# A change to a kernel

A Trainium2 kernel in raw Bass. Each change is traced through the code before it is run; then its result is given, and at the end why.

## The inputs

From the reference program:

~~~python
D_MODEL = 1024
BATCH = 1
SEQ = 256
DEPTH = 1
RET_HEADS = 8
RET_HEAD_DIM = 64
RET_WIDTH = RET_HEADS * RET_HEAD_DIM
RET_CHUNK = 128
MLA_HEADS = 8
MLA_NOPE_DIM = 64
MLA_ROPE_DIM = 32
MLA_V_DIM = 64
MLA_Q_RANK = 256
MLA_KV_RANK = 128
MLA_WIDTH = MLA_HEADS * MLA_V_DIM
MIX_WIDTH = RET_WIDTH + MLA_WIDTH
IN_WIDTH = 4 * RET_WIDTH + MLA_Q_RANK + MLA_KV_RANK + MLA_ROPE_DIM
D_FF = 2816
CONV_WIDTH = 3
Q_BLOCK = 128
ROPE_BASE = 10000.0
EPS = 1e-6
DEPTH_2 = 2
GRID_W = 64
CTX_LEN = 256
LN_EPS = 1e-5
HEAD_DIM = 64
N_HEADS_A = D_MODEL // (2 * HEAD_DIM)
V_DIM = 2 * HEAD_DIM
QK_W = N_HEADS_A * 2 * HEAD_DIM
V_W = N_HEADS_A * V_DIM
ATTN_OUT = V_W
ATTN_SCALE = HEAD_DIM ** -0.5
ROPE_AXIS_PAIRS = HEAD_DIM // 4
CHUNK = 128
SGU_GROUPS = 4
SGU_W = D_MODEL // 2
SGU_GC = SGU_W // SGU_GROUPS
AB_IN = 2 * QK_W + V_W + 2 * SGU_W
AB_OUT = ATTN_OUT + SGU_W
AB_SPLITS = [QK_W, 2 * QK_W, 2 * QK_W + V_W, 2 * QK_W + V_W + SGU_W]
POOL_WINDOWS = (2, 4, 8, 16)
P_HEADS = 8
def setup_inputs(seed=0):
    out = dict(first_inputs(seed))
    for name, value in second_inputs(seed + 1).items():
        if name != "x":
            out[name + "_2"] = value
    return out
def setup_inputs(seed=0):
    import zlib
    import numpy as np
    out = dict(_drawn_inputs(seed))
    spreads = {}
    factors = {'ret_gn_w': 21.324,
     'mla_q_norm_w': 8.0,
     'mla_kv_norm_w': 7.782,
     'ffn_norm_w': 3.328,
     'conv_b': 14.672,
     'ada_b_2': 2.952,
     'diff_lam_2': 5.43,
     'diff_norm_g_2': 21.4,
     'sgu_ln_g_2': 23.136,
     'sgu_ln_b_2': 47.829,
     'sgu_b_2': 7.76,
     'pool_scale_2': 4.804}
    for name, (base, spread) in spreads.items():
        noise = np.random.default_rng([zlib.crc32(name.encode()), seed]).standard_normal(out[name].shape)
        drawn = base * np.exp(spread * noise) if base else spread * noise
        out[name] = __import__('jax').numpy.asarray(drawn.astype(out[name].dtype))
    for name, factor in factors.items():
        out[name] = (out[name] * factor).astype(out[name].dtype)
    return out
~~~

## The kernel

This version passes the check below. Parts that the changes do not touch are left out, as marked.

~~~python
import math
import numpy as np
import concourse.bass as bass
from concourse import mybir
F32 = mybir.dt.float32
F32R = mybir.dt.float32r
F16 = mybir.dt.float16
U32 = mybir.dt.uint32
I32 = mybir.dt.int32
ALU = mybir.AluOpType
ACT = mybir.ActivationFunctionType
AX = mybir.AxisListType.X
# ... lines 13 to 28 left out
    at = 0
# ... lines 30 to 36 left out
T_IN, T_UQ, T_UKV, T_WO, T_UP, T_DN, T_AB, T_ABO = 0, 8, 10, 23, 31, 75, 97, 129
T_PEER = (141, 431)
T_PIN, T_PG, T_PO, T_END = 413, 421, 423, 703
STAGE = ([(T_IN, "in"), (T_UQ, "lat"), (T_UKV + 1, "in"), (T_WO, "wo"), (T_UP, "up"), (T_DN, "dn"), (T_AB, "ab"), (T_ABO, "abo"),
          (T_PEER[0], "peer0"), (T_PIN, "pool"), (T_PEER[1], "peer1")])
# ... lines 42 to 45 left out
def in_tile(i, p):
    return T_IN + 4 * i + p + (3 if i >= 2 else 0)
# ... lines 48 to 63 left out
    def mark(self, *events, by=1):
        self.n += by
        for e in events:
            self.when[e] = self.n
        return self.sem, by
    def at(self, event):
        return self.sem, self.when[event] if self.strict else self.when.get(event, 1)
    def now(self):
        return self.sem, max(self.n, 1)
class Tally:
    def _nothing(self, *a, **k):
        return self
    matmul = transpose = activation = tensor_tensor = tensor_scalar = scalar_tensor_tensor = _nothing
    tensor_copy = tensor_reduce = reciprocal = bn_stats = bn_aggr = max = max_index = match_replace = _nothing
    memset = iota = affine_select = dma_start = indirect_dma_start = wait_ge = then_inc = _nothing
ADA_TASK = [(l, qn) for l in range(2) for qn in range(6)]
ADA_FRONT, ADA_LAST = 5, 11
def ada_plan():
# ... lines 82 to 96 stand in the diff
ADA_PLAN = ada_plan()
def ada_two(i):
    return i < 2
def ada_half(i):
    return 0 if ada_two(i) else i % 2
def ada_reads(i):
    return i - 1 if i < 3 else 1 if i == 3 else i - 2
FOLD_BANK = ((1,), (7,), (7, 3), (1,), (1,), (0, 1), (0,), (0,), (0, 1), (6,), (6,), (0, 1))
FOLD_AT = (0, 0, 0, 0, 0, 0, 0, 0, 0, 0, 256, 0)
SC_AFTER = {11: ((0, 0), (0, 4), (1, 0), (1, 4)), 15: ((0, 8), (1, 8), (0, 12), (1, 12))}
U_BANK = (1, 4, 6)
def lo_on_dve(n):
    return not any(T + 16 <= n < T + 80 and n % 2 == T % 2 for T in T_PEER)
def bc(ap, shape):
    return ap.to_broadcast(shape)
class Plan:
    def __init__(self, nc, A, out):
# ... lines 114 to 135 left out
        self.psum = nc.alloc_psum_tensor("psum", [128, 8, 512], F32)
# ... lines 137 to 161 left out
        self.cT = a("cT", 33960, [128, 2, 3, 256], F32R)
# ... lines 163 to 193 left out
        self.S = a("S", 0, [128, 128, 256])
# ... lines 195 to 220 left out
        for key, at in (("abo", 30720), ("peer0", 2048), ("pool", 13312), ("peer1", 2048)):
# ... lines 222 to 231 left out
        self.mu, self.vr, self.mx, self.rsu = s(16), s(16), s(16), s(16)
# ... lines 233 to 291 left out
    def weight_tiles(self):
# ... lines 293 to 301 left out
        src += [A["ab_in"][4 * c + p] for c in AB_CHUNK for p in range(4)]
        src += [A["ab_out"][6 * c + p] for c in range(2) for p in ABO_TILE]
        for l in range(2):
            if l:
                src += [A["pool_in"][n] for n in range(8)]
                src += [A["pool_grp"][n] for n in range(2)]
                src += [A["pool_out"][n] for n in range(8)]
            src += [A["peer_wq"][l, n] for n in range(16)]
            src += [A["peer_u"][l, n] for n in range(128)]
# ... lines 311 to 316 stand in the diff
    return f(p[0]), f(p[1])
def half(v, tb, c):
    return v[:, tb, c * 512:(c + 1) * 512]
def mm3_both(q, b, l, r, start, stop):
    if not stop:
        q.matmul(b[:, :].rearrange("p (z t) -> p z t", z=2), l[0], r, start=start, stop=False)
        return q.matmul(b[:, 0:256], l[1], r[:, 0], start=False, stop=False)
    q.matmul(b[:, 0:256], l[1], r[:, 0], start=False, stop=False)
# ... lines 325 to 332 left out
def pe_fold(q, P, slot):
    for kind, i in ADA_PLAN.get(slot, []):
# ... lines 335 to 342 left out
        if i == 0:
            q.wait_ge(*P.stage("wo")[2].at(("x1", 0, 1)))
        elif i in (9, 10):
            q.wait_ge(*P.stage("peer0")[2].at(("y", 1, 0)))
        if i in (2, 3):
            q.wait_ge(*P.stage("up")[2].at(("conv", 21)))
# ... lines 349 to 361 left out
    return (P.ada_act if ADA_TASK[i][1] in (2, 5) else P.ada_dve).at(("fold", i))
# ... lines 363 to 420 left out
        for tb in range(2):
# ... lines 422 to 424 left out
def pe_latents(q, P):
    iact = P.stage("in")[1]
    pe = P.stage("lat")[0]
    for tb in range(2):
        q.wait_ge(*iact.at(("ev", 0, tb)))
        for k in range(3):
            o = k % 2 * 256 + tb * 128
            t = q.transpose(P.ps[4 + k // 2][:, o:o + 128], P.P5[:, tb, 2048 + k * 128:2176 + k * 128], P.ident[:, :])
            if tb and k:
                t.then_inc(*pe.mark(("cT", k // 2)))
def pe_up_latents(q, P):
    pe, act, dve = P.stage("lat")
    for k in range(2):
        sl = pe_take(q, P, T_UQ + k)
        q.wait_ge(*dve.at(("cT", 2 * k)))
        for i, (lo, hi) in enumerate(((0, 480), (480, 768))):
            for tb in range(2):
                t = mm3(q, P.ps[4 + 2 * i + tb][:, 0:hi - lo],
                        cut(both(P.cT), lambda v: v[:, k, tb * 128:(tb + 1) * 128]), cut(sl, lambda v: v[:, lo:hi]),
                        k == 0, k == 1)
                if k or (i and tb):
                    t.then_inc(*pe.mark(("mq", i, tb), *([("used", T_UQ + k)] if i and tb else [])))
    sl = pe_take(q, P, T_UKV)
    for c in range(2):
        for tb in range(2):
            q.wait_ge(*act.at(("mq", c, tb)))
            t = mm3(q, P.ps[4 + 2 * c + tb][:, :], cut(both(P.cT), lambda v: v[:, 2, tb * 128:(tb + 1) * 128]),
                    cut(sl, lambda v: v[:, c * 512:(c + 1) * 512]), True, True)
            t.then_inc(*pe.mark(("mk", c, tb), *([("used", T_UKV)] if c and tb else [])))
# ... lines 454 to 520 left out
        for tb in range(2):
# ... lines 522 to 552 left out
def pe_mla_out(q, P):
    mdve = P.stage("mla")[2]
    pe = P.stage("wo")[0]
# ... lines 556 to 563 left out
def pe_turns(q, P, pe, banks, src, first, slot=None):
    for tb in range(2):
        if tb and slot:
            pe_fold(q, P, slot)
# ... lines 568 to 578 left out
    (1, p, (tb,)) for tb in range(2) for p in range(1, 4)]
def pe_wo(q, P):
    iact = P.stage("in")[1]
    rdve = P.stage("ret")[2]
    pe, act, dve = P.stage("wo")
    for j, halves in [(j, (0, 1)) for j in range(6)] + [(j, (tb,)) for tb in range(2) for j in (6, 7)]:
        c, p = WO_TILE[j]
        n = T_WO + j
# ... lines 587 to 589 left out
        for ks in range(2):
# ... lines 591 to 594 left out
            for tb in halves:
                if k == 4:
                    q.wait_ge(*(rdve.at(("mask", 6 + tb)) if c else iact.at(("ev", 4, tb))))
# ... lines 598 to 601 left out
def pe_ret_out(q, P):
    rdve = P.stage("ret")[2]
    pe = P.stage("wo")[0]
    for g in range(2):
        q.wait_ge(*rdve.at(("mix", g)))
# ... lines 607 to 611 left out
def pe_up(q, P):
    wpe, wact, wdve = P.stage("wo")
    pe, act, dve = P.stage("up")
    pe_turns(q, P, pe, (2, 3, 6, 7),
             lambda k, tb: (P.hn[:, tb, k * 128:(k + 1) * 128], (dve if k // 4 else act).at(("hn", tb, k // 4))),
             [wdve.at(("lo", k)) for k in (1, 3, 5, 7)], ("wo_end",))
    for f in range(22):
        b = P.ps[f % 4]
        for part in range(2):
            n = T_UP + 2 * f + part
            sl = pe_take(q, P, n)
            if part == 0:
# ... lines 624 to 627 left out
            for k in range(8):
                if f == 0 and part == 0:
                    q.wait_ge(*dve.at(("lo", k)))
                t = mm3(q, b[:, part * 256:part * 256 + 256], cut(sl, lambda v: v[:, k * 128:(k + 1) * 128]),
                        cut(both(P.hT), lambda v: v[:, k, :]), k == 0, k == 7)
            t.then_inc(*pe.mark(("used", n)))
            pe_fold(q, P, ("up", 2 * f + part))
DN_BANK = (4, 5, 6, 0)
def pe_down(q, P):
    udve = P.stage("up")[2]
    pe, act, dve = P.stage("dn")
    for k, halves in [(k, (0, 1)) for k in range(19)] + [(k, (tb,)) for tb in range(2) for k in range(19, 22)]:
        n = T_DN + k
        sl = pe_take(q, P, n)
        q.wait_ge(*udve.at(("aT", k)))
        for tb in halves:
# ... lines 644 to 650 left out
        if k < 19:
            pe_fold(q, P, ("dn", k))
def pe_ab(q, P):
    dpe, dact, ddve = P.stage("dn")
    pe, act, dve = P.stage("ab")
    pe_turns(q, P, pe, (4, 5, 6, 7),
             lambda k, tb: (P.xr[:, tb, k * 128:(k + 1) * 128], (ddve if k // 4 else dact).at(("xn", tb, k // 4))),
             (ddve.at(("x2", 0, 0)), ddve.at(("x2", 0, 1)), ddve.at(("x2", 1, 0)), fold_out(P, 2)), ("dn_end",))
    for i, c in enumerate(AB_CHUNK):
        ctx = 2 <= c < 6
        for p in range(4):
            n = T_AB + 4 * i + p
# ... lines 663 to 681 left out
def ab_bank(P, i, z, tb):
# ... lines 683 to 686 left out
    if z == 0:
        return fold_out(P, 4) if tb else P.stage("dn")[2].at(("x2", 1, 1))
    return fold_out(P, 2) if tb else P.stage("up")[2].at(("conv", 18))
# ... lines 690 to 714 left out
        h, tb = n // 2, n % 2
# ... lines 716 to 773 left out
    for tb in range(2):
# ... lines 775 to 798 left out
    for tb in range(2):
        for j in range(3, 6):
            tile(1, j, (tb,))
def pe_pool(q, P):
    vpe, vact, vdve = P.stage("peer0")
    pe, act, dve = P.stage("pool")
    pe_turns(q, P, pe, (0, 1, 2, 3),
             lambda k, tb: (P.xr[:, tb, k * 128:(k + 1) * 128], ln_out(vact, vdve, tb, k // 4)),
             (fold_out(P, 8), fold_out(P, 8), vdve.at(("us", 63)), vdve.at("gates1")), ("v_end",))
# ... lines 808 to 833 left out
        elif k in (4, 6):
            q.wait_ge(*dve.at(("mTf", (k - 4) // 2)))
        for tb in range(2):
# ... lines 837 to 872 left out
def act_hi(q, P, n):
    while P.hi_next <= min(n, T_END - 1):
        m = P.hi_next
        P.hi_next += 1
        w = P.src[m].shape[1]
        if m == 0:
            for z in range(2):
                c = slice(512 * z, 512 * z + 512)
                q.wait_ge(*P.line(f"first{z}_loaded").at("first"))
                q.activation(P.spl[:, 0, c], P.ring[:, 0, c], ACT.Copy).then_inc(
                    *P.hi.mark(("first", z), *([0] if z else [])))
            continue
        q.wait_ge(*P.ld[m % SLOTS].at(m))
        if m >= SLOTS:
            q.wait_ge(*P.used(m - SLOTS))
        q.activation(P.spl[:, m % SLOTS, 0:w], P.ring[:, m % SLOTS, 0:w], ACT.Copy).then_inc(*P.hi.mark(m))
def act_gates(q, P, slot):
    for kind, i in ADA_PLAN.get(slot, []):
# ... lines 891 to 904 left out
def act_row(q, P, name, dst, r, w=1024):
# ... lines 906 to 915 left out
def act_ready_sqrt(q, P, i):
    q.wait_ge(*P.set_dve.at("eps"))
    q.activation(P.none[:, i:i + 1], P.eps1[:, 0:1], ACT.Sqrt).then_inc(*P.line("none").mark())
def act_in(q, P):
# ... lines 920 to 926 left out
    for k in range(8):
        if k % 2 == 0:
            q.wait_ge(*P.line(f"xT{k // 2}_loaded").at("xT"))
        q.activation(P.hT[:, 0, k, :], P.xTf[:, k, :], ACT.Copy, scale=P.wcol("attn", k)).then_inc(*act.mark(("hT", k)))
        if k in (1, 3, 7):
            act_hi(q, P, (0, 1, 1, 2)[k // 2])
    q.dma_start(P.xr[:, :, :], A["x"].rearrange("(t p) d -> p t d", p=128)).then_inc(
        *P.line("x_loaded").mark("x", by=16))
# ... lines 935 to 944 stand in the diff
                q.activation(P.ss1, P.ss1, ACT.Sqrt).then_inc(*act.mark("sd1"))
                q.wait_ge(*dve.at("rs1"))
            elif (i, p) == (1, 1):
                act_latents(q, P)
            elif (i, p) == (1, 2):
                q.wait_ge(*dve.at("ang"))
                q.activation(P.cs[:, 1, :, :], P.cs[:, 2, :, :], ACT.Sin).then_inc(*act.mark("sin"))
                q.wait_ge(*dve.at("angabs"))
                kk = P.tmpR[:, 0, 0:64].rearrange("p (t f) -> p t f", t=2)
                q.wait_ge(*P.set_dve.at("eps"))
                q.activation(P.cs[:, 0, :, :], kk, ACT.Sin, scale=-1.0, bias=P.eps1[:, 2:3]).then_inc(*act.mark("cos"))
# ... lines 956 to 966 left out
            if p == 3:
                if i == 1:
                    act_hi(q, P, T_UKV)
# ... lines 970 to 985 left out
    for tb in range(2):
# ... lines 987 to 999 left out
def act_latents(q, P):
# ... lines 1001 to 1005 left out
        for tb in range(2):
# ... lines 1007 to 1010 left out
    for k in range(3):
        q.wait_ge(*pe.at(("cT", k // 2)))
        q.activation(P.cT[:, 0, k, :], P.ps[4 + k // 2][:, k % 2 * 256:k % 2 * 256 + 256], ACT.Copy,
                     scale=P.wcol("qn", k) if k < 2 else P.wcol("kvn")).then_inc(*act.mark(("cT", k)))
    for ss, name in ((P.ss2, "2"), (P.ss3, "3")):
        q.wait_ge(*dve.at("ms" + name))
        q.activation(ss, ss, ACT.Sqrt).then_inc(*act.mark("sd" + name))
def act_up_latents(q, P):
    pe, act, dve = P.stage("lat")
    act_hi(q, P, T_UKV + 1)
    q.wait_ge(*dve.at("rs2"))
    for i, (lo, hi) in enumerate(((0, 480), (480, 768))):
        for tb in range(2):
            q.wait_ge(*pe.at(("mq", i, tb)))
# ... lines 1025 to 1031 stand in the diff
            q.wait_ge(*pe.at(("mk", c, tb)))
            v = P.ps[4 + 2 * c + tb][:, :].rearrange("p (h d) -> p h d", d=128)
            q.activation(P.mk[:, tb, 4 * c:4 * c + 4, 0:64], v[:, :, 0:64], ACT.Copy,
                         scale=P.rs3[:, tb:tb + 1]).then_inc(*act.mark(("mk", c, tb)))
            q.activation(P.mv[:, tb, c * 256:(c + 1) * 256].rearrange("p (h d) -> p h d", d=64), v[:, :, 64:128],
                         ACT.Copy, scale=P.rs3[:, tb:tb + 1]).then_inc(*act.mark(("mv", c, tb)))
def act_mla_turned(q, P, name, dst):
    pe, act, dve = P.stage("mla")
    for g in range(4):
# ... lines 1041 to 1052 left out
def act_mla_exp(q, P, s):
    pe, act, dve = P.stage("mla")
    n = heads(s, 0)[0]
    if n is not None:
# ... lines 1057 to 1060 left out
        for t, (a, b) in enumerate(((0, 128), (128, 384))):
            q.activation(e[:, a:b], e[:, a:b], ACT.Exp, bias=mx[:, n, t:t + 1],
                         accum_out=rsu[:, n, t:t + 1]).then_inc(*act.mark(*([("x", n)] if t else [])))
def act_wo(q, P):
    rdve = P.stage("ret")[2]
    pe, act, dve = P.stage("wo")
    ract = P.stage("ret")[1]
    def turned(g):
        q.wait_ge(*pe.at(("turn", g)))
        for k in (2 * g, 2 * g + 1):
            p = P.ps[(2, 3, 6, 7)[g]][:, k % 2 * 256:k % 2 * 256 + 256]
            if k < 4:
                q.activation(P.hT[:, 0, k, :], p, ACT.Copy, scale=P.wcol("gn", k)).then_inc(*act.mark(("hi", k)))
            else:
                q.activation(P.mxm[:, 0, k - 4, :], p, ACT.Copy).then_inc(*act.mark(("hi", k)))
    def square(g):
        q.wait_ge(*rdve.at(("gna", g)))
        q.activation(P.ro2[:, g, :], P.ro[:, g, :], ACT.Square).then_inc(*ract.mark(("gnsq", g)))
    def squares(c, tb):
        q.wait_ge(*dve.at(("x1", c, tb)))
        q.wait_ge(*act.now())
        if c == 0 and tb == 0:
            q.wait_ge(*rdve.at(("gnb", 1)))
        q.activation(P.ro2[:, tb, :], half(P.xr, tb, c), ACT.Square,
# ... lines 1085 to 1102 stand in the diff
    for tb in range(2):
        squares(1, tb)
        act_root(q, act, dve, P.rs4, tb, "4")
        q.wait_ge(*dve.at(("rs4", tb)))
        q.activation(half(P.hn, tb, 0), half(P.xr, tb, 0), ACT.Copy, scale=P.rs4[:, tb:tb + 1]).then_inc(
            *P.line("up_act").mark(("hn", tb, 0)))
        if tb == 0:
            act_hi(q, P, T_UP + 1)
def act_root(q, act, dve, rs, tb, name):
    q.wait_ge(*dve.at(("ms" + name, tb)))
    w = rs[:, tb:tb + 1]
    q.activation(w, w, ACT.Sqrt).then_inc(*act.mark(("sd" + name, tb)))
def act_consts_ab(q, P):
    A = P.A
    q.wait_ge(*P.stage("wo")[0].at(("turn", 1)))
# ... lines 1118 to 1125 left out
def act_up(q, P):
    wdve = P.stage("wo")[2]
    pe, act, dve = P.stage("up")
    for k in range(8):
        if k % 2 == 0:
            q.wait_ge(*pe.at(("turn", k // 2)))
        q.activation(P.hT[:, 0, k, :], P.ps[(2, 3, 6, 7)[k // 2]][:, k % 2 * 256:k % 2 * 256 + 256], ACT.Copy,
                     scale=P.wcol("ffn", k)).then_inc(*act.mark(("hi", k)))
    act_consts_ab(q, P)
    act_hi(q, P, T_UP + 1)
# ... lines 1136 to 1142 stand in the diff
        if 0 <= f < 22:
            q.wait_ge(*pe.at(("used", T_UP + 2 * f + 1)))
            if f >= 2:
                q.wait_ge(*dve.at(("prod", f - 2)))
            for part in range(2):
                ff = f + 22 * part
                q.activation(P.cv[:, f % 2, part * 256:part * 256 + 256],
                             P.ps[f % 4][:, part * 256:part * 256 + 256], ACT.Identity,
# ... lines 1151 to 1157 stand in the diff
                q.wait_ge(*dve.at(("aT", f - 2)))
            q.activation(P.sg[:, f % 2, :], P.cv[:, f % 2, 0:256], ACT.Silu).then_inc(*act.mark(("silu", f)))
# ... lines 1160 to 1166 stand in the diff
            if j == 0:
                q.wait_ge(*P.line("ctx_loaded").at("ctx"))
                q.wait_ge(*P.ada_dve.at(("fold", 1)))
            x = P.cTf[:, j, :]
            q.activation(x, x, ACT.Identity, scale=P.adx[:, 1, j:j + 1], bias=P.adx[:, 0, j:j + 1]).then_inc(
                *act.mark(("cT", j)))
            q.wait_ge(*act.at(("cT", j)))
            q.activation(P.cR[:, 0, j, :], x, ACT.Copy).then_inc(*act.mark(("cR", j)))
    act_ready_sqrt(q, P, 1)
    for tb in range(2):
# ... lines 1177 to 1182 left out
        q.activation(half(P.xr, tb, 0), half(P.xr, tb, 0), ACT.Copy, scale=P.rs5[:, tb:tb + 1]).then_inc(
            *act.mark(("xn", tb, 0)))
        if tb == 0:
            act_hi(q, P, T_AB + 1)
            q.dma_start(P.lamr[:, 0:256], P.A["lam"].to_broadcast([128, 256])).then_inc(
                *P.line("lam_loaded").mark("lam", by=16))
def act_turned(q, pe, act, ps, tmp, scale, shift):
    for k in range(8):
        if k % 2 == 0:
            q.wait_ge(*pe.at(("turn", k // 2)))
        q.activation(tmp[:, k // 2, k % 2 * 256:k % 2 * 256 + 256], ps[k // 2][:, k % 2 * 256:k % 2 * 256 + 256],
                     ACT.Identity, scale=scale[:, k:k + 1], bias=shift[:, k:k + 1]).then_inc(*act.mark(("turn", k)))
def act_ab(q, P):
    pe, act, dve = P.stage("ab")
    dpe, dact, ddve = P.stage("da")
    q.wait_ge(*dve.at("folds"))
    act_turned(q, pe, act, P.ps[4:8], P.tmpb, P.adc[:, 0, 1, :], P.adc[:, 0, 0, :])
# ... lines 1200 to 1206 stand in the diff
                if name == "KT" and hf == 0:
                    q.wait_ge(*P.ada_pe.at(("fold", ADA_FRONT - 1)))
                for g in (2 * hf, 2 * hf + 1):
                    q.wait_ge(*dpe.at((name, g)))
                    q.activation(dst[:, 2 * g:2 * g + 2, :], P.ps[b + g % 2][:, :].rearrange("p (k t) -> p k t", k=2),
                                 ACT.Copy).then_inc(*dact.mark((name, g)))
            if (i, p) == (1, 2):
                q.wait_ge(*dve.at("lm"))
                q.activation(P.lm[:, 2:4], P.lm[:, 0:2], ACT.Exp).then_inc(*act.mark("lm"))
# ... lines 1216 to 1218 left out
            elif (i, p) == (7, 1):
                for tb in range(2):
                    q.wait_ge(*dve.at(("gvar", tb)))
                    v = P.gag[:, 2 * tb + 1:2 * tb + 2]
                    q.activation(v, v, ACT.Sqrt).then_inc(*act.mark(("gsd", tb)))
# ... lines 1224 to 1239 left out
def act_diff_step(q, P, s):
    pe, act, dve = P.stage("da")
    n, nm, nt, nv = ab_step(s)
    if n is not None:
        for m in range(2):
# ... lines 1245 to 1247 left out
            q.activation(P.ex(n, m), P.ps[4 + m][:, :], ACT.Exp, bias=P.nm[:, 2 * n + m:2 * n + m + 1],
# ... lines 1249 to 1255 left out
        h, tb = nv // 2, nv % 2
# ... lines 1257 to 1260 left out
def act_head_rms(q, P, h0):
# ... lines 1262 to 1264 left out
    q.activation(w, w, ACT.Sqrt).then_inc(*act.mark(("hsd", h0)))
def act_ln(q, P, key, act, dve, first):
    yy = P.ln[key][3][:, :].rearrange("p (t n) -> p t n", t=2)
    act_ready_sqrt(q, P, ("abo", "peer0", "pool", "peer1").index(key) + 2)
    for tb in range(2):
        v = P.lag[:, 2 * tb + 1:2 * tb + 2]
        q.wait_ge(*dve.at(("var", tb)))
        q.activation(v, v, ACT.Sqrt, bias=P.eps1[:, 1:2]).then_inc(*act.mark(("sd", tb)))
        q.wait_ge(*dve.at(("nb", tb)))
        q.activation(half(P.xr, tb, 1), half(yy, tb, 1), ACT.Identity, scale=v, bias=P.lnb[:, tb:tb + 1]).then_inc(
            *act.mark(("ln", tb, 1)))
        if tb == 0:
            act_hi(q, P, first + 1)
def ln_out(act, dve, tb, c):
    return (act if c else dve).at(("ln", tb, c))
def act_abo(q, P):
    pe, act, dve = P.stage("abo")
    def turned(*groups):
        for g in groups:
            j = (0, 1, 4, 5, 2, 3).index(g)
            q.wait_ge(*pe.at(("turn", g)))
            if j >= 2:
                q.wait_ge(*dve.at(("lo", (0, 1, 4, 5, 2, 3)[j - 2])))
            elif j == 0:
                q.wait_ge(*dve.at("dg"))
            x, p = P.tmpm[:, j % 2, :], P.ps[(2, 3, 2, 3, 0, 1)[g]][:, :]
            if g < 4:
                q.activation(x, p, ACT.Copy, scale=P.dg).then_inc(*act.mark(("turn", g)))
            else:
                q.activation(x, p, ACT.Copy).then_inc(*act.mark(("turn", g)))
    act_hi(q, P, T_ABO + 2)
    turned(0, 1)
    act_diff_step(q, P, 19)
    turned(4, 5)
    act_diff_step(q, P, 20)
    act_hi(q, P, T_ABO + 3)
# ... lines 1301 to 1303 left out
    act_hi(q, P, T_ABO + 5)
    turned(2, 3)
    act_hi(q, P, T_ABO + 12)
    act_ln(q, P, "abo", act, dve, T_PEER[0])
def act_peer(q, P, l):
    T = T_PEER[l]
    before = P.stage(("abo", "pool")[l])
# ... lines 1311 to 1313 left out
    q.wait_ge(*before[2].at(("folds", l, 1)))
    act_turned(q, pe, act, P.ps, tmp, P.adc[:, l, 3, :], P.adc[:, l, 2, :])
    act_hi(q, P, T + 2)
# ... lines 1317 to 1321 left out
    for f in range(16):
        act_hi(q, P, T + f + 2)
# ... lines 1324 to 1328 left out
        for tb, g0 in SC_AFTER.get(f, ()):
# ... lines 1330 to 1332 left out
    for p in range(32):
        act_hi(q, P, T + 16 + 2 * p + 2)
        if p:
            act_u2(q, P, l, p - 1)
        act_hi(q, P, T + 16 + 2 * p + 3)
# ... lines 1338 to 1343 left out
    for g in range(32):
        act_hi(q, P, T + 16 + 66 + 2 * g)
# ... lines 1346 to 1351 left out
        if g:
            act_hi(q, P, T + 16 + 67 + 2 * g)
        act_u(q, P, l, 31 + g)
    for j in range(128):
# ... lines 1356 to 1360 left out
        act_hi(q, P, T + 144 + min(j + 2, 128 if l == 0 else 127))
# ... lines 1362 to 1370 left out
    else:
        act_ready_sqrt(q, P, 5)
        for tb in (1, 0):
            v = P.lag[:, 2 * tb + 1:2 * tb + 2]
            q.wait_ge(*dve.at(("var", tb)))
            q.activation(v, v, ACT.Sqrt, bias=P.eps1[:, 1:2]).then_inc(*act.mark(("sd", tb)))
# ... lines 1377 to 1397 left out
def act_pool(q, P):
# ... lines 1399 to 1404 left out
    q.wait_ge(*dve.at(("folds", 1, 0)))
    act_turned(q, pe, act, P.ps, tmp, P.adc[:, 1, 1, :], P.adc[:, 1, 0, :])
    for c in range(2):
        for p in range(4):
            act_hi(q, P, T_PIN + 4 * c + p + 2)
        for tb in range(2):
            q.wait_ge(*pe.at(("k", c, 7, tb)))
            q.activation(half(P.pp, tb, c), P.ps[4 + 2 * c + tb][:, :], ACT.Copy).then_inc(*act.mark(("pp", c, tb)))
    act_hi(q, P, T_PO)
    for g in range(4):
# ... lines 1415 to 1419 left out
        if g % 2:
            act_hi(q, P, T_PG + g // 2 + 2)
    act_hi(q, P, T_PO + 8)
    act_ln(q, P, "pool", act, dve, T_PEER[1])
# ... lines 1424 to 1437 left out
def dve_ada(q, P, slot):
    for kind, i in ADA_PLAN.get(slot, []):
        if kind == "step":
            task, k = i // 8, i % 8
            ring, acc, abr, row = P.ada(task)
            q.wait_ge(*P.ald[i % ASLOTS].at(i))
            if i == 0:
                q.wait_ge(*P.stage("in")[1].at("silu"))
            if k == 0:
                q.wait_ge(*P.abl[task % 2].at(task))
                if task:
                    q.wait_ge(*P.ada_pe.at(("fold", ada_reads(task))))
            for z in range(2 if ada_two(task) else 1):
                if i:
                    q.wait_ge(*P.ada_dve.at(("acc", z, i - 1)))
                a = acc[:, z if ada_two(task) else ada_half(task), :]
                q.scalar_tensor_tensor(
# ... lines 1455 to 1461 stand in the diff
        if kind == "fold" and ADA_TASK[i][1] not in (2, 5):
            l, qn = ADA_TASK[i]
            nz = 2 if ada_two(i) else 1
            for z in range(nz):
                q.wait_ge(*P.ada_pe.at(("cols", i, nz - 1)))
                q.tensor_scalar(P.adx[:, qn, :] if z else P.adc[:, l, {0: 0, 1: 1, 3: 2, 4: 3}[qn], :],
                                P.ps[FOLD_BANK[i][0]][:, FOLD_AT[i] + 8 * z:FOLD_AT[i] + 8 * z + 8], 1.0 if qn in (1, 4) else 0.0,
                                None, ALU.add).then_inc(
                    *P.ada_dve.mark(("cols", i, z), *([("fold", i)] if z == nz - 1 else [])))
# ... lines 1471 to 1503 left out
def dve_in(q, P):
    pe, act, dve = P.stage("in")
    for i, v in enumerate((EPS, LN_EPS, math.pi / 2, 0.0)):
        q.memset(P.eps1[:, i:i + 1], v).then_inc(*P.set_dve.mark(*(["eps"] if i == 3 else [])))
    q.wait_ge(*P.set_pool.at("iota"))
    q.tensor_copy(P.iot16[:, :], P.iot[:, :]).then_inc(*P.set_dve.mark("iot16"))
    q.wait_ge(*P.line("cols_loaded").at("cols"))
    for k in range(8):
        q.wait_ge(*act.at(("hT", k)))
        split_lo(q, dve, (P.hT[:, 0, k, :], P.hT[:, 1, k, :]), P.xTf[:, k, :], P.wcol("attn", k), ("hT", k))
# ... lines 1514 to 1524 stand in the diff
                dve_mla_max(q, P, s)
            if (i, p) == (4, 2):
                dve_mla_out(q, P)
            dve_ada(q, P, ("in", n))
            for s in RET_STEPS.get((i, p), ()):
                dve_ret_mask(q, P, s)
                if s in (5, 6):
                    dve_mixed_lo(q, P, s - 3)
            if n == 3:
                dve_rstd(q, dve, act, P.ss1, P.rs1, 1024, ("sq1", 1), "1")
            elif (i, p) == (1, 1):
                dve_latents(q, P)
            elif (i, p) == (1, 2):
                q.wait_ge(*act.at("cos"))
                for tb in range(2):
# ... lines 1540 to 1548 stand in the diff
                x = P.mq[:, p, :, 64:96]
                dve_rope(q, dve, x, x, 16, P.cs[:, 0, p, 0:32:2], P.cs[:, 1, p, 0:32:2],
                         [P.tmpR[:, 2, j * 128:(j + 1) * 128] for j in range(4)], ("mqr", p))
def dve_angles(q, P):
    dve = P.stage("in")[2]
    ang = P.cs[:, 2, :, :]
    kk = P.tmpR[:, 0, 0:64].rearrange("p (t f) -> p t f", t=2)
    q.wait_ge(*P.line("pos_loaded").at("pos"))
    q.tensor_copy(P.posf, P.posi[:, :]).then_inc(*dve.mark())
    q.wait_ge(*P.line("invf_loaded").at("invf"))
    for tb in range(2):
        q.wait_ge(*dve.now())
        q.tensor_scalar(ang[:, tb, :], P.invf[:, :], P.posf[:, tb:tb + 1], None, ALU.mult).then_inc(*dve.mark())
    q.wait_ge(*dve.now())
    q.tensor_scalar(kk, ang, 1.0 / TWO_PI, MAGIC, ALU.mult, ALU.add).then_inc(*dve.mark())
    q.wait_ge(*dve.now())
    q.tensor_scalar(kk, kk, MAGIC, None, ALU.subtract).then_inc(*dve.mark())
    for v in (C1, C2, C3):
        q.wait_ge(*dve.now())
        q.scalar_tensor_tensor(out=ang, in0=kk, scalar=-v, in1=ang, op0=ALU.mult, op1=ALU.add).then_inc(*dve.mark())
    q.wait_ge(*dve.now())
    q.tensor_scalar(ang, ang, 3.1415925, -3.1415925, ALU.min, ALU.max).then_inc(*dve.mark("ang"))
    q.wait_ge(*dve.now())
    q.scalar_tensor_tensor(out=kk, in0=ang, scalar=-1.0, in1=ang, op0=ALU.mult, op1=ALU.max).then_inc(
        *dve.mark("angabs"))
# ... lines 1574 to 1586 left out
def dve_latents(q, P):
# ... lines 1588 to 1591 left out
    for k in range(3):
        q.wait_ge(*act.at(("cT", max(k, 1))))
        split_lo(q, dve, (P.cT[:, 0, k, :], P.cT[:, 1, k, :]), P.ps[4 + k // 2][:, k % 2 * 256:k % 2 * 256 + 256],
                 P.wcol("qn", k) if k < 2 else P.wcol("kvn"), ("cT", k))
# ... lines 1596 to 1623 left out
    for tb in range(2):
# ... lines 1625 to 1639 left out
def dve_ret_mean(q, P, g):
    pe, act, dve = P.stage("ret")
    m = P.mu[:, 8 * g:8 * g + 8]
    x = P.ps[2 + g][:, :].rearrange("p (a d) -> p a d", d=64)
    q.wait_ge(*pe.at(("o", 4 * g + 3)))
    q.tensor_reduce(m, x, AX, ALU.add).then_inc(*dve.mark())
    q.wait_ge(*dve.now())
    q.tensor_scalar(m, m, 1.0 / 64, None, ALU.mult).then_inc(*dve.mark())
    q.wait_ge(*dve.now())
    q.tensor_tensor(P.ro[:, g, :].rearrange("p (a d) -> p a d", d=64), x, bc(m.unsqueeze(2), [128, 8, 64]),
                    ALU.subtract).then_inc(*dve.mark(("gna", g)))
def dve_ret_var(q, P, g):
    act, dve = P.stage("ret")[1:]
    w = P.vr[:, 8 * g:8 * g + 8]
    q.wait_ge(*act.at(("gnsq", g)))
    q.tensor_reduce(w, P.ro2[:, g, :].rearrange("p (a d) -> p a d", d=64), AX, ALU.add).then_inc(*dve.mark())
    q.wait_ge(*dve.now())
    q.tensor_scalar(w, w, 1.0 / 64, EPS, ALU.mult, ALU.add).then_inc(*dve.mark(("gnb", g)))
def dve_ret_out(q, P):
    act, dve = P.stage("ret")[1:]
    q.wait_ge(*act.at("gnsd"))
    q.reciprocal(P.vr, P.vr).then_inc(*dve.mark("gnr"))
    q.wait_ge(*P.stage("in")[1].at(("ev", 4, 1)))
    for g in range(2):
        x = P.ro[:, g, :].rearrange("p (a d) -> p a d", d=64)
        y = P.mixed[:, :, 256 * g:256 * g + 256]
        q.wait_ge(*dve.at("gnr"))
        q.tensor_tensor(x, x, bc(P.vr[:, 8 * g:8 * g + 8].unsqueeze(2), [128, 8, 64]), ALU.mult).then_inc(
            *dve.mark(("gnx", g)))
        q.wait_ge(*dve.at(("gnx", g)))
        q.tensor_tensor(y, y, P.ro[:, g, :].rearrange("p (t n) -> p t n", t=2), ALU.mult).then_inc(
            *dve.mark(("mix", g)))
def dve_mixed_lo(q, P, g):
    pe, act, dve = P.stage("wo")
    for k in (2 * g, 2 * g + 1):
        x = P.ps[(2, 3, 6, 7)[g]][:, k % 2 * 256:k % 2 * 256 + 256]
        q.wait_ge(*act.at(("hi", 2 * g + 1)))
        if k < 4:
            split_lo(q, dve, (P.hT[:, 0, k, :], P.hT[:, 1, k, :]), x, P.wcol("gn", k), ("lo", k))
        else:
            split_lo(q, dve, (P.mxm[:, 0, k - 4, :], P.mxm[:, 1, k - 4, :]), x, None, ("lo", k))
def dve_wo(q, P):
    pe, act, dve = P.stage("wo")
    def sums(c, tb):
        x = half(P.xr, tb, c)
# ... lines 1685 to 1706 stand in the diff
        q.wait_ge(*dve.now())
        q.tensor_scalar(half(P.hn, tb, 1), half(P.xr, tb, 1), P.rs4[:, tb:tb + 1], None, ALU.mult).then_inc(
            *P.line("up_dve").mark(("hn", tb, 1)))
def dve_up(q, P):
    pe, act, dve = P.stage("up")
    dve_lo(q, P, T_UP + 1)
    dve_ada(q, P, ("wo_end",))
    for k in range(8):
        q.wait_ge(*act.at(("hi", k // 2 * 2 + 1)))
        split_lo(q, dve, (P.hT[:, 0, k, :], P.hT[:, 1, k, :]),
                 P.ps[(2, 3, 6, 7)[k // 2]][:, k % 2 * 256:k % 2 * 256 + 256], P.wcol("ffn", k), ("lo", k))
# ... lines 1718 to 1724 stand in the diff
                ff = f + 22 * part
                o = P.cv[:, f % 2, part * 256:part * 256 + 256]
                p = P.ps[f % 4][:, part * 256:part * 256 + 256]
                for j in (1, 2):
                    if j == 2:
                        q.wait_ge(*dve.now())
                    q.scalar_tensor_tensor(out=o[:, j:256], in0=p[:, 0:256 - j],
                                           scalar=P.wcol("cw", (2 - j) * 44 + ff), in1=o[:, j:256], op0=ALU.mult,
# ... lines 1733 to 1741 stand in the diff
                            ALU.subtract).then_inc(*dve.mark(("aT", f - 1)))
        if 0 <= f < 22:
            s = P.sg[:, f % 2, :]
            q.wait_ge(*act.at(("silu", f)))
            q.wait_ge(*dve.now())
            q.tensor_tensor(s, s, P.cv[:, f % 2, 256:512], ALU.mult).then_inc(*dve.mark(("prod", f)))
# ... lines 1748 to 1755 stand in the diff
            q.tensor_tensor(P.cR[:, 1, j, :], P.cTf[:, j, :], P.cR[:, 0, j, :].bitcast(F32), ALU.subtract).then_inc(
                *dve.mark(("cR", j)))
    dve_lo(q, P, T_AB)
    for tb in range(2):
        q.wait_ge(*pe.at(("y", 21, tb)))
        for c in range(2):
            x = half(P.xr, tb, c)
            q.tensor_tensor(x, x, P.ps[DN_BANK[2 * tb + c]][:, :], ALU.add).then_inc(*dve.mark(("x2", tb, c)))
        dve_rstd2(q, dve, act, P.ss5, P.rs5, 1024, tb, "5")
# ... lines 1765 to 1767 left out
def dve_folds(q, P, dve, *norms):
    q.wait_ge(*P.ada_dve.now())
    for l, w in norms:
# ... lines 1771 to 1775 left out
        q.tensor_tensor(sh, sh, P.cols8("lb", i), ALU.add).then_inc(*dve.mark(("folds", l, w)))
def dve_ab(q, P):
# ... lines 1778 to 1780 left out
    q.tensor_tensor(P.adc[:, 0, 1, :], P.adc[:, 0, 1, :], P.cols8("fn"), ALU.mult).then_inc(*dve.mark("folds"))
    dve_ada(q, P, ("dn_end",))
    dve_lo(q, P, T_AB + 1)
    dve_splits(q, P, P.tmpb, act, dve)
    dve_lo(q, P, T_AB + 2)
# ... lines 1786 to 1789 left out
        for tb in range(2):
# ... lines 1791 to 1796 left out
        q.wait_ge(*act.at(("ev", i, tb)))
        if i == 0:
            q.wait_ge(*P.line("tab_loaded").at("tab"))
        v = x[:, tb, c % 2 * 512:c % 2 * 512 + 512].rearrange("p (h d) -> p h d", d=64)
        dve_rope(q, dve, v, v, 32, P.tab[:, t, tb, :], P.tab[:, t + 1, tb, :], [P.tmpb[:, j, 0:256] for j in range(4)],
                 ("rope", name, tb, c % 2))
    ropes = {(1, 0): (0, 0), (1, 1): (0, 1), (2, 0): (1, 0), (2, 1): (1, 1), (4, 1): (3, 0), (4, 2): (3, 1),
             (5, 0): (4, 0), (5, 1): (4, 1)}
    for i, c in enumerate(AB_CHUNK):
# ... lines 1806 to 1812 stand in the diff
                    for c2 in range(2):
                        x = half(P.xr, tb, c2)
                        q.tensor_tensor(x, x, P.fnr[:, c2 * 512:(c2 + 1) * 512], ALU.mult).then_inc(
                            *dve.mark(("x3", tb, c2)))
            name, hf = AB_TURN.get((i, p), ("", 0))
            if name == "KTc":
                if hf == 0:
                    q.wait_ge(*P.ada_pe.at(("fold", ADA_FRONT - 1)))
                for g in (2 * hf, 2 * hf + 1):
# ... lines 1822 to 1882 left out
        h, tb = nv // 2, nv % 2
# ... lines 1884 to 1896 left out
    for tb in range(2):
# ... lines 1898 to 1904 left out
    for tb in ((0, 1), (0,), (1,))[p]:
# ... lines 1906 to 1964 left out
    for tb in range(2):
# ... lines 1966 to 1992 left out
    for tb in range(2):
# ... lines 1994 to 1999 left out
    for tb in range(2):
# ... lines 2001 to 2004 left out
    for tb in range(2):
# ... lines 2006 to 2010 left out
def dve_splits(q, P, tmp, act, dve, n=None):
# ... lines 2012 to 2023 left out
def dve_modulated(q, P, key, pe, act, dve, n=None):
# ... lines 2025 to 2099 left out
def dve_route_out(q, P, l, tb, pe, act, dve):
# ... lines 2101 to 2107 left out
    dve_lo(q, P, T_PEER[l] + 16 + 31 + 32 * tb)
# ... lines 2109 to 2140 left out
def dve_lo(q, P, upto=None):
    while upto is None or P.lo_next <= upto:
        n = P.lo_next
        P.lo_next += 1
        if n == 0:
            for z in range(2):
                c = slice(512 * z, 512 * z + 512)
                q.wait_ge(*P.hi.at(("first", z)))
                q.tensor_tensor(P.low[:, 0, c], P.ring[:, 0, c], P.spl[:, 0, c].bitcast(F32),
                                ALU.subtract).then_inc(*P.lo_dve.mark(("first", z), *([0] if z else [])))
        elif lo_on_dve(n):
            w = P.src[n].shape[1]
            q.wait_ge(*P.hi.at(n))
            q.tensor_tensor(P.low[:, n % SLOTS, 0:w], P.ring[:, n % SLOTS, 0:w],
                            P.spl[:, n % SLOTS, 0:w].bitcast(F32), ALU.subtract).then_inc(*P.lo_dve.mark(n))
            dve_sums(q, P, n)
            if upto is None:
                return
def dve_sums(q, P, n):
    for l, T in enumerate(T_PEER):
# ... lines 2161 to 2173 left out
    P.sum_next[l] = p + 1
# ... lines 2175 to 2182 left out
def dve_peer(q, P, l):
    T = T_PEER[l]
# ... lines 2185 to 2192 left out
    for tb in range(2):
# ... lines 2194 to 2226 left out
    for j in range(66, 128):
        dve_lo(q, P, T + 144 + j)
        dve_ws(q, P, j, act, dve)
        dve_ada_cols(q, P, ("v", l, j - 3))
        dve_ada(q, P, ("v", l, j))
# ... lines 2232 to 2234 left out
    for tb in range(2):
# ... lines 2236 to 2239 left out
def dve_pool(q, P):
# ... lines 2241 to 2245 left out
    dve_ada(q, P, ("v_end",))
# ... lines 2247 to 2268 left out
    for tb in range(2):
# ... lines 2270 to 2305 left out
def pe_peer(q, P, l):
    T = T_PEER[l]
# ... lines 2308 to 2330 left out
        for tb, g0 in SC_AFTER.get(f, ()):
# ... lines 2332 to 2358 left out
    for tb, chunks in ((0, (0, 1)), (1, (0,)), (1, (1,))):
        for j in range(125, 128):
            pe_v(q, P, l, j, (tb,), chunks)
def pe_u(q, P, l, p):
# ... lines 2363 to 2369 left out
    for d in range(2):
        n = T_PEER[l] + 16 + 2 * p + d
# ... lines 2372 to 2390 left out
def pe_v(q, P, l, j, halves=(0, 1), chunks=(0, 1)):
    pe, act, dve = P.stage(f"peer{l}")
    n = T_PEER[l] + 144 + j
    sl = pe_take(q, P, n)
    q.wait_ge(*dve.at(("ws", j)))
    for tb in halves:
# ... lines 2397 to 2415 left out
def pool_program(q, P):
# ... lines 2417 to 2425 left out
    for n in range(T_END):
        for l in range(2):
            if n == T_PEER[l] + 208:
# ... lines 2429 to 2453 left out
    q.dma_start(P.ada(s // 8)[0][:, s % ASLOTS, :],
                P.A["ada_w"][l, k * 128:(k + 1) * 128, qn * 1024:(qn + 1) * 1024]).then_inc(
        *P.ald[s % ASLOTS].mark(s, by=16))
def sp_ada_bias(q, P, i):
    l, qn = ADA_TASK[i]
    if i >= 2:
        q.wait_ge(*P.ada_dve.at(("step", 8 * (i - 2))))
    if i in (0, 5, 11):
# ... lines 2462 to 2473 stand in the diff
            if kind == "step":
                n = T_PEER[slot[1]] + 144 + slot[2] + 5 if slot[0] == "v" else ADA_AFTER[slot[0]](slot[1])
                if s + ASLOTS < 96 and (s + ASLOTS < 40 or s >= 40) and (s + ASLOTS < 88 or s >= 88):
                    after.setdefault(n, []).append(("step", s + ASLOTS))
                i = s // 8 + 2
                if s % 8 == 0 and i < 12 and i not in (5, 6, 11):
                    after.setdefault(n, []).append(("bias", i))
    return after
def sp_program(q, P):
# ... lines 2483 to 2485 left out
            *P.line(f"xT{n}_loaded").mark("xT", by=16))
        sp_load(q, P, n)
    ada = sp_ada_slots()
    for n in range(4, T_END):
        for l in range(2):
            if n == T_PEER[l] + 11:
                for tb in range(2):
                    for c in range(2):
# ... lines 2494 to 2500 stand in the diff
                    *P.line("x_back").mark(l, by=16))
        sp_load(q, P, n)
        for kind, i in ada.get(n, []):
            (sp_ada if kind == "step" else sp_ada_bias)(q, P, i)
    o = P.out.rearrange("(t p) d -> p t d", p=128)
    for tb in (1, 0):
        for c in range(2):
            w = slice(c * 512, (c + 1) * 512)
# ... lines 2509 to 2519 left out
    P = Plan(nc, A, out)
# ... lines 2521 to 2556 left out
def _two_k(w, width=512):
# ... lines 2558 to 2561 left out
    for c in range(nc_):
        part = v[:, :, :, c * width:(c + 1) * width]
        o[c, :, :, :, 0:part.shape[3]] = part.transpose(0, 2, 1, 3)
# ... lines 2565 to 2576 left out
    I = {k: _np.asarray(v) for k, v in inputs.items()}
# ... lines 2578 to 2629 left out
~~~

## The check

Each version is built for the chip and then run in the instruction-level simulator with its race detector on. The run must end, and the outputs must be finite and agree with the reference within bounds. A version can fail by a data race, a semaphore race, a deadlock, NaN or inf, wrong values, a read of memory that it has not written, or a refusal by the build. The simulator fills memory that was never written with NaN and refuses most reads of bytes that still belong to an earlier tile.

## Change 1, to the kernel above

~~~diff
--- before.py
+++ after.py
@@ -82,15 +82,15 @@
     plan = {}
     def put(kind, i, *slot):
         plan.setdefault(slot, []).append((kind, i))
-    places = [("in", n) for n in (5, 7, 13, 14, 19, 20)] + [("wo", 4), ("wo", 5)]
-    places += [("up", 2 * f) for f in (2, 4, 6, 9, 11, 14, 16, 18)]
-    places += [("dn", k) for k in range(22)] + [("dn", 8), ("dn", 16)]
+    places = [("in", n) for n in (5, 7, 13, 14, 19, 20, 21)] + [("wo", 4)]
+    places += [("up", 2 * f) for f in (2, 4, 6, 9, 11, 14, 16, 18, 20, 21)]
+    places += [("dn", k) for k in range(20)] + [("dn", 8), ("dn", 16)]
     places.sort(key=lambda s: (("in", "wo", "up", "dn").index(s[0]), s[1]))
-    places += [("v", 0, 66 + s + s // 5) for s in range(48)] + [("v", 1, 66 + 2 * s) for s in range(8)]
+    places += [("v", 0, 68 + s + s // 5) for s in range(48)] + [("v", 1, 68 + 2 * s) for s in range(8)]
     for s, slot in enumerate(places):
         put("step", s, *slot)
-    folds = [("wo_end",), ("up", 42), ("dn", 9), ("dn", 17), ("dn_end",)]
-    folds += [("v", 0, places[8 * i + 7][2] + 3) for i in range(5, 9)] + [("v_end",), ("v_end",), ("v", 1, 84)]
+    folds = [("wo_end",), ("up", 38), ("dn", 9), ("dn", 15), ("dn_end",)]
+    folds += [("v", 0, places[8 * i + 7][2] + 3) for i in range(5, 9)] + [("v_end",), ("v_end",), ("v", 1, 86)]
     for i, slot in enumerate(folds):
         put("fold", i, *slot)
     return plan
@@ -311,6 +311,8 @@
             src += [A["peer_v"][l, n] for n in range(128)]
         assert len(src) == T_END
         return src
+def ahead(n):
+    return n + (2 if n < 5 else 3)
 def both(t):
     return t[:, 0], t[:, 1]
 def cut(p, f):
@@ -935,10 +937,9 @@
     for i in range(5):
         for p in range(4):
             n = in_tile(i, p)
-            act_hi(q, P, n + 2)
-            if n == 1:
+            act_hi(q, P, ahead(n))
+            if n == 2:
                 act_ready_sqrt(q, P, 7)
-            elif n == 2:
                 act_rows(q, P)
             elif n == 3:
                 q.wait_ge(*dve.at("ms1"))
@@ -1025,7 +1026,7 @@
             q.activation(P.mq[:, tb, lo // 96:hi // 96, :].rearrange("p h d -> p (h d)"),
                          P.ps[4 + 2 * i + tb][:, 0:hi - lo], ACT.Copy, scale=P.rs2[:, tb:tb + 1]).then_inc(
                 *act.mark(("mq", i, tb)))
-    act_hi(q, P, T_UKV + 2)
+    act_hi(q, P, T_UKV + 3)
     q.wait_ge(*dve.at("rs3"))
     for c in range(2):
         for tb in range(2):
@@ -1085,18 +1086,16 @@
                      accum_out=P.ss4[:, 2 * c + tb:2 * c + tb + 1]).then_inc(*act.mark(("sq", c, tb)))
     turned(2)
     turned(3)
-    act_hi(q, P, T_WO + 2)
+    act_hi(q, P, T_WO + 3)
     square(0)
     act_ready_sqrt(q, P, 0)
     square(1)
-    for n in range(6):
-        act_hi(q, P, T_WO + n + 2)
-        if n == 0:
-            q.wait_ge(*rdve.at(("gnb", 1)))
-            q.activation(P.vr, P.vr, ACT.Sqrt).then_inc(*ract.mark("gnsd"))
-        elif n == 3:
-            turned(0)
-            turned(1)
+    act_hi(q, P, T_WO + 4)
+    q.wait_ge(*rdve.at(("gnb", 1)))
+    q.activation(P.vr, P.vr, ACT.Sqrt).then_inc(*ract.mark("gnsd"))
+    act_hi(q, P, T_WO + 6)
+    turned(0)
+    turned(1)
     act_hi(q, P, T_UP)
     squares(0, 0)
     squares(0, 1)
@@ -1136,7 +1135,7 @@
     for n in range(24):
         f = n - 1
         if n < 23:
-            act_hi(q, P, T_UP + 2 * n + 2)
+            act_hi(q, P, min(T_UP + 2 * n + 3, T_DN + 2))
         if f >= 1:
             q.wait_ge(*dve.at(("prod", f - 1)))
             q.activation(P.aT[:, 0, f - 1, :], P.sg[:, (f - 1) % 2, :], ACT.Copy).then_inc(*act.mark(("aT", f - 1)))
@@ -1151,7 +1150,7 @@
                              scale=P.wcol("cw", 88 + ff), bias=P.wcol("cb", ff)).then_inc(
                     *act.mark(*([("ev", f)] if part else [])))
         if n < 22:
-            act_hi(q, P, T_UP + 2 * n + 3)
+            act_hi(q, P, T_UP + 2 * n + 4)
         if 0 <= f < 22:
             q.wait_ge(*dve.at(("conv0", f)))
             if f >= 2:
@@ -1160,7 +1159,7 @@
 def act_down(q, P):
     pe, act, dve = P.stage("dn")
     for k in range(20):
-        act_hi(q, P, T_DN + k + 2 + (k == 19))
+        act_hi(q, P, T_DN + k + 3)
         act_gates(q, P, ("dn", k))
         if 4 <= k < 20 and k % 2 == 0:
             j = k // 2 - 2
@@ -1200,7 +1199,7 @@
     act_hi(q, P, T_AB + 1)
     for i, c in enumerate(AB_CHUNK):
         for p in range(4):
-            act_hi(q, P, T_AB + 4 * i + p + 2)
+            act_hi(q, P, T_AB + 4 * i + p + 3)
             name, hf = AB_TURN.get((i, p), ("KTc", 0))
             if name != "KTc":
                 dst, b = (P.KT[:, :, 256:512], 6) if name == "KT" else (P.QT, 4)
@@ -1455,7 +1454,7 @@
                     out=a, in0=ring[:, i % ASLOTS, :], scalar=P.sc_[:, 8 * z + k:8 * z + k + 1],
                     in1=abr[:, task % 2, :] if k == 0 else a, op0=ALU.mult, op1=ALU.add).then_inc(
                     *P.ada_dve.mark(("acc", z, i), ("acc", 1, i), ("step", i)))
-    if slot[0] != "v":
+    if slot[0] not in ("v", "up", "dn"):
         dve_ada_cols(q, P, slot)
 def dve_ada_cols(q, P, slot):
     for kind, i in ADA_PLAN.get(slot, []):
@@ -1514,11 +1513,12 @@
         if k in (1, 3):
             dve_lo(q, P, k // 2)
     dve_lo(q, P, 2)
-    dve_angles(q, P)
     for i in range(5):
         for p in range(4):
             n = in_tile(i, p)
-            dve_lo(q, P, n + 2)
+            dve_lo(q, P, ahead(n))
+            if n == 1:
+                dve_angles(q, P)
             if i == 3 and p < 2:
                 dve_ret_rope(q, P, 1, p)
             for s in MLA_STEPS.get((i, p), ()):
@@ -1540,9 +1540,8 @@
                     dve_key_rope(q, P, tb)
             elif (i, p) == (1, 3):
                 for tb in range(2):
-                    dve_lo(q, P, T_UKV + tb)
                     dve_ret_rope(q, P, 0, tb)
-                dve_lo(q, P, T_UKV + 2)
+                dve_lo(q, P, T_UKV + 3)
             elif i == 2 and p < 2:
                 if p == 0:
                     q.wait_ge(*P.stage("lat")[1].at(("mq", 1, 1)))
@@ -1685,22 +1684,21 @@
         q.wait_ge(*pe.at(("k", c, 3, tb)))
         q.tensor_tensor(x, x, P.ps[(0, 4)[c] + tb][:, :], ALU.add).then_inc(*dve.mark(("x1", c, tb)))
     dve_ret_mean(q, P, 0)
-    for n in range(6):
-        dve_lo(q, P, T_WO + n + 2)
-        if n == 0:
-            dve_ret_mean(q, P, 1)
-            dve_ret_var(q, P, 0)
-            dve_ret_var(q, P, 1)
-        elif n == 1:
-            dve_ret_out(q, P)
-        elif n == 3:
-            dve_mixed_lo(q, P, 0)
-            dve_mixed_lo(q, P, 1)
-        dve_ada(q, P, ("wo", n))
-    dve_lo(q, P, T_UP)
+    dve_lo(q, P, T_WO + 3)
+    dve_ret_mean(q, P, 1)
+    dve_ret_var(q, P, 0)
+    dve_ret_var(q, P, 1)
+    dve_lo(q, P, T_WO + 4)
+    dve_ret_out(q, P)
+    dve_lo(q, P, T_WO + 6)
+    dve_mixed_lo(q, P, 0)
+    dve_mixed_lo(q, P, 1)
+    dve_ada(q, P, ("wo", 4))
+    dve_lo(q, P, T_WO + 7)
     q.wait_ge(*P.line("x_loaded").at("x"))
     sums(0, 0)
     sums(0, 1)
+    dve_lo(q, P, T_UP)
     for tb in range(2):
         sums(1, tb)
         dve_rstd2(q, dve, act, P.ss4, P.rs4, 1024, tb, "4")
@@ -1718,7 +1716,7 @@
     for n in range(24):
         f = n - 1
         if n < 23:
-            dve_lo(q, P, T_UP + 2 * n + 2)
+            dve_lo(q, P, min(T_UP + 2 * n + 3, T_DN + 2))
         if 0 <= f < 22:
             q.wait_ge(*act.at(("ev", f)))
             for part in range(2):
@@ -1733,9 +1731,10 @@
                                            op1=ALU.add).then_inc(
                         *dve.mark(*([("conv", f) if part else ("conv0", f)] if j == 2 else [])))
         if n < 22:
-            dve_lo(q, P, T_UP + 2 * n + 3)
+            dve_lo(q, P, T_UP + 2 * n + 4)
             for part in range(2):
                 dve_ada(q, P, ("up", 2 * n + part))
+                dve_ada_cols(q, P, ("up", 2 * n + part - 3))
         if f >= 1:
             q.wait_ge(*act.at(("aT", f - 1)))
             q.tensor_tensor(P.aT[:, 1, f - 1, :], P.sg[:, (f - 1) % 2, :], P.aT[:, 0, f - 1, :].bitcast(F32),
@@ -1748,8 +1747,9 @@
 def dve_down(q, P):
     pe, act, dve = P.stage("dn")
     for k in range(22):
-        dve_lo(q, P, min(T_DN + k + 2, T_DN + 21))
+        dve_lo(q, P, min(T_DN + k + 3, T_DN + 21))
         dve_ada(q, P, ("dn", k))
+        dve_ada_cols(q, P, ("dn", k - 3))
         if 5 <= k < 21 and k % 2:
             j = k // 2 - 2
             q.wait_ge(*act.at(("cR", j)))
@@ -1806,7 +1806,7 @@
         for p in range(4):
             if p == 0 and i and AB_BANK[i - 1][1]:
                 evz(i - 1)
-            dve_lo(q, P, T_AB + 4 * i + p + 2)
+            dve_lo(q, P, T_AB + 4 * i + p + 3)
             if (i, p) == (0, 1):
                 q.wait_ge(*P.line("fnr_loaded").at("fnr"))
                 for tb in range(2):
@@ -2462,12 +2462,12 @@
         q.wait_ge(*P.set_pool.at("abr0" if i == 0 else ("vbr0", i // 6)))
     q.dma_start(P.ada(i)[2][0:1, i % 2, :], P.A["ada_b"][l:l + 1, qn * 1024:(qn + 1) * 1024]).then_inc(
         *P.abl[i % 2].mark(i, by=16))
-ADA_AFTER = {"in": lambda n: T_IN + n + 6, "wo": lambda n: T_WO + n + 6, "up": lambda n: T_UP + n + 6,
-             "dn": lambda n: T_DN + n + 6}
+ADA_AFTER = {"in": lambda n: T_IN + n + 5, "wo": lambda n: T_WO + n + 5, "up": lambda n: T_UP + n + 5,
+             "dn": lambda n: T_DN + n + 5}
 def sp_ada_slots():
     after = {5: [("bias", 0), ("bias", 1)] + [("step", s) for s in range(ASLOTS)]}
     for l, s0 in enumerate((40, 88)):
-        after[T_PEER[l] + 144 + 69] = [("bias", s0 // 8)] + [("bias", 6)] * (l == 0) + [
+        after[T_PEER[l] + 144 + 67] = [("bias", s0 // 8)] + [("bias", 6)] * (l == 0) + [
             ("step", s) for s in range(s0, s0 + ASLOTS)]
     for slot, here in ADA_PLAN.items():
         for kind, s in here:
@@ -2494,7 +2494,7 @@
                         q.wait_ge(*P.stage(f"peer{l}")[2].at(("xw", tb, c)))
                 q.dma_start(P.xsc[l, :, :], P.xr[:, :, :].rearrange("p t n -> p (t n)")).then_inc(
                     *P.line("x_saved").mark(l, by=16))
-            elif n == T_PEER[l] + 211:
+            elif n == T_PEER[l] + 244:
                 q.wait_ge(*P.stage(f"peer{l}")[2].at(("ws", 63)))
                 q.wait_ge(*P.line("x_saved").at(l))
                 q.dma_start(P.xr[:, :, :].rearrange("p t n -> p (t n)"), P.xsc[l, :, :]).then_inc(
~~~

### Trace

1. Diff, in order.
- `ada_plan`: new slots for steps 6, 7 and 16-39, v steps start at 68, folds 1 and 3 move to `("up", 38)` and `("dn", 15)`.
- `ahead(n)`: n+2 below 5, else n+3.
- `act_in`/`dve_in`: lookahead 3; `act_ready_sqrt` and `dve_angles` move.
- UKV: split lookahead 13.
- `act_wo`/`dve_wo`: loops unrolled.
- `up`/`dn`/`ab`: lookahead one tile deeper.
- `dve_ada_cols`: three slots late for up and dn.
- SP: `ADA_AFTER` +5, v ada start at T+211, `x_back` at T+244.

2. Plan counts. Front places: 7 + 1 + 10 + 22 = 40, against 6 + 2 + 8 + 24 = 40 before. Steps 0-6 sit in "in", 7 at wo 4, 8-17 at up 4, 8, 12, 18, 22, 28, 32, 36, 40, 42, and 18-39 in dn. Step 15 is up 36 and fold 1 is up 38. Step 23 is dn 5 and fold 2 is dn 9. Step 31 is dn 12 (dn 8 is double) and fold 3 is dn 15. Step 39 is dn 19 and fold 4 is dn_end. V steps: last 68+47+9 = 124, below 128; l=1 ends at 82 and folds at 86. Every fold follows its eighth step.

3. Are all slots visited? `("wo", 4)` is called explicitly and wo 5 holds nothing now. `act_gates` still visits dn 9 for fold 2 (qn 2). Delayed cols: fold 1 needs 2n+part-3 = 38, so n=20, part 1, and the loop reaches 43. Fold 3 needs k-3 = 15, so k=18 of 22. Both run once, since `slot[0] not in ("v", "up", "dn")` removes the old call. Fold 0 (wo_end) and fold 4 (dn_end) keep the direct call.

4. Can a delayed cols cause a cycle or lose a PSUM result? Step 16 (task 2, k=0) at DVE up 40 waits `ada_pe fold 1`, which PE issues after tile up 38. DVE at n=20 has already met `ev 19`, which needs used up 39, so this is ready. The act wait `ada_dve fold 1` sits at dn k=4, and DVE marks it inside `dve_up`. Bank 1: fold 3 cols are read at DVE dn 18, before step 39 at dn 19. Fold 4 on bank 1 comes at dn_end and needs step 39's accumulator, so if it waits for that on `ada_dve`, the count is past the cols. PE fold 3 keeps its `conv 21` wait for bank 1. The next folds reuse `acc` through `fold(ada_reads(task))`: task 4 starts at dn 13 and waits fold 2 at dn 9. Closed as far as printed.

5. Lookahead against slots. SP starts its loop at `range(4, T_END)`, consistent with four slots. `act_hi(m)` waits `used(m-4)`, so hi(n+3) waits used(n-1). "in": n=4 gives 6, n=5 gives 8 (tiles 7, 8; used 3, 4), n=7 gives 10 (used 6). `act_up_latents`: hi(11) waits used(7); hi(13) comes after the `("mq",1,1)` wait, which is used(9). DVE at (1,3) reaches lo(10) first, so PE can run tile 10 while DVE waits for hi(13). n=11: hi(14) waits used(10), whose mk work needs only lo(10) and cT. n=22: hi(25) waits used(21). No cycle in printed lines.

6. Do moved pieces keep their producers? `act_ready_sqrt` waits "eps", which DVE marks first of all. `dve_angles` at n=1 writes `tmpR` and `cs`; its readers at (1,2) wait "ang" and "angabs", and ropes come later. The `elif` chain still separates n=2 from n=3.

7. `act_wo`/`dve_wo`. hi(26) waits used(22), then squares; DVE lo(26), then the second mean and the vars on `gnsq`. hi(27) waits used(23), WO tile j=0, before `gnsd`; before the change `gnsd` needed only used(21). Does j=0 need the retention result? k==4 is where PE takes a bank wait, which suggests the MLA half comes first for each c, with turns 2 and 3 already copied. Then `turned(0)` follows hi(29), which waits used(25), j=2. If j=2 needed turn 0 this would hang; `WO_TILE` is left out. Separate k==4 waits for both c on banks (0,4)[c]+tb fit an order that puts both MLA halves in j=0-3, and halves (0,1) for j<6 also fit. DVE mirrors the order: lo(27) before `dve_ret_out`, lo(29) before `dve_mixed_lo`. lo(30) precedes `sums(0, ·)`, and hi(31) waits used(27), after the mixed lows. No printed line closes a cycle.

8. "up": n=10: hi(T_UP+23) waits used(19), f=9 part 1, the tile `ev 9` needs anyway. hi(T_UP+24) waits used(20), f=10 part 0, which needs `conv` of f=6 and lo(20), both done. n=22: min(78, 77) = 77, the old bound. "dn": k=0 hi(78) waits used(74), the last up tile; k=19 hi(97) waits used(93), dn 18, finished with both halves before the split tail. DVE caps at 96. `cR`: act k=4, DVE k=5, no loop.

9. "ab": first hi(T_AB+3) waits used(96); last is T_AB+34 = 131 = T_ABO+2, exactly what `act_abo` asks next. Chunk evacuations on act are left out; PE needing an evacuation that act issues behind used of the same tile is a possible hang, not shown.

10. SP order. Slot up u: reload after tile u+5, and DVE reaches the slot having asked for at most u+4. in 7: tile 12 is loaded, then SP waits for step 1, which DVE runs before lo(13). wo 4: DVE asked lo(29), reload after 32. v: DVE at j asks tile j, reload at j+5. No cycle.

11. V start. Before, `x_back` at T+211 made SP wait `ws 63` ahead of the ada loads at T+213. Now the loads come at T+211 and that wait is at T+244. Is the ring region still guarded? The list begins with bias 5 or 11, and `sp_ada_bias` waits `set_pool vbr0`, from Pool's block at T+208; that block and `sp_ada`'s own wait are left out, so at least one gate stays. `ws 63` needs v tile 63 at most, so stopping after tile 67 cannot hang. T_PEER[1]+244 = 675, below 703, so `x_back` is issued for both layers; a consumer waiting for it inside the loop before about j=95 would hang, and none is printed.

12. Legality: no operand, dtype or partition change; bytes are unchanged.

13. Weighing: plan counts, slot coverage and the up/dn chains close with numbers. The riskiest new waits are `gnsd` and `turned(0)` behind used(23) and used(25), supported by the k==4 first-write waits. Next is the ada reload ahead of the `ws 63` wait, held by `vbr0`. A hang is the likeliest failure, but nothing printed forces it; the forecast is a pass.

Verdict before the run: it passes the check (chance of passing: 75 in 100).

### Result

The version failed with a data race.

~~~text
PsumBankConflict: PSUM bank conflict (core 0): PE WRITE(psum) and the earlier DVE READ(psum) both use PSUM bank 4, partitions 0-31, and nothing orders them: the earlier instruction is DVE instruction #41 and engine PE is only synchronized with DVE instructions through #40.
Prior Instruction I-19441 : DVE TensorScalarPtr wait:S[s_lat_act]>=6 out=[dt.float32r@cT_87_set+1024:[[1536, 128], [1, 256]]] in=[dt.float32@psum_set+2304:[[4096, 128], [1, 256]], dt.float32@cols_56_set+13:[[288, 128], [1, 1]], dt.float32@cT_87_set+256:[[1536, 128], [1, 256]]] op0=AluOpType.mult reverse0=False op1=AluOpType.subtract reverse1=False apply_transpose=False is_tensor_scalar_addr=False is_scalar_tensor_tensor=True is_tensor_tensor_scan=False negate_second_output=False  update:S[s_lat_dve]++1
Current Instruction I-308 :  PE Matmult wait:S[s_lat_dve]>=3 out=[dt.float32@psum_set+2048:[[4096, 128], [1, 480]]] in=[dt.float32r@spl_51_set+3072:[[5120, 128], [1, 480]], dt.float32r@cT_87_set:[[1536, 128], [1, 128]]] start_tensor_calc=True stop_tensor_calc=False tile_size=(128, 128) tile_position=(0, 0) 
~~~

## Why change 1 failed

Another version passed the same check. Against the failing version:

~~~diff
--- before.py
+++ after.py
@@ -438,7 +438,7 @@
     pe, act, dve = P.stage("lat")
     for k in range(2):
         sl = pe_take(q, P, T_UQ + k)
-        q.wait_ge(*dve.at(("cT", 2 * k)))
+        q.wait_ge(*dve.at(("cT", 2)))
         for i, (lo, hi) in enumerate(((0, 480), (480, 768))):
             for tb in range(2):
                 t = mm3(q, P.ps[4 + 2 * i + tb][:, 0:hi - lo],
~~~

The message pairs the first matmul of `pe_up_latents` with a DVE `split_lo` in `dve_latents`. The message counts offsets in elements: the DVE read starts at psum element 2304, and the matmul writes 480 columns from 2048. With 512 fp32 elements to a bank, 2304 is bank 4, column 256, so this is k=1: `P.ps[4 + k // 2][:, k % 2 * 256:...]`. PE writes `P.ps[4][:, 0:480]` after `q.wait_ge(*dve.at(("cT", 2 * k)))`, which at k=0 covers only cT 0 (`S[s_lat_dve]>=3`). The k=1 read is DVE #41, and PE is synchronized through #40.

That wait stood in the passing kernel too. There `dve_lo(q, P, n + 2)` at n=5 stopped at tile 7. Tile 8 (T_UQ) was split at n=6, after `dve_latents`, so the tile-8 low half that PE takes likely ordered all three cT reads as well. `ahead(5)` is 8, which puts that split before `dve_latents`.

The repair waits for `("cT", 2)` at k=0. DVE marks it after cT 1, so the wait covers the bank 4 read and also the cT 2 read of bank 5, which the tb=1 matmul writes. It is a cure. The rule comes from the message and the PSUM page: two engines on one bank and quadrant must be ordered. That page measures wrong reads and PSUM_COLLISION on trn2, so a chip is at risk whenever the accesses overlap; this kernel on a chip is not run.

The trace in hindsight. Step 5 went wrong. It noted "n=5 gives 8 (tiles 7, 8; used 3, 4)" and tested only for cycles. It never asked what the old place of `dve_lo(8)` had been ordering. It assumed that running a split earlier can only affect slots and deadlock. The printed code showed the rest: `dve_lo` comes at the top of the loop, `dve_latents` follows at `(i, p) == (1, 1)`, which is n=5, and `("cT", 2 * k)` gives cT 0 for k=0, while cT 0 and cT 1 share bank 4 and the matmul writes columns 0 to 479.

Step 5 also said that the mk work "needs only lo(10) and cT"; `pe_up_latents` also waits `act.at(("mq", c, tb))`. That is harmless, since `act_up_latents` issues those marks before `act_hi(q, P, T_UKV + 3)`. Its four slots are false too: the message has `spl` at 5120 elements per partition and tile 8 at 3072, which is slot 3 of five slots of 1024. So `act_hi(m)` waits for `used(m-5)`, and the `used` numbers that steps 5, 7, 8, 9 and 13 derive from m-4 are one too high. The real waits are weaker, so this does not add a hang.

Step 13 ranked a hang as the likeliest failure, although only step 4 had looked for PSUM reads that lose their ordering, and only for the delayed cols. The hangs it feared in steps 7 and 9 did not occur in the passing version, which keeps those lines.

To carry over. When a change moves a tile split earlier on an engine's queue, list that engine's PSUM reads that it now precedes. For each one, check that the consumer's explicit wait covers the last read of every bank it overwrites, not only the operand it needs.
